# A change to a kernel

A Trainium2 kernel in raw Bass. Each change is traced through the code before it is run; then its result is given, and at the end why.

## The inputs

From the reference program:

~~~python
D_MODEL = 1024
BATCH = 1
SEQ = 512
DEPTH = 2
GRID_W = 64
CTX_LEN = 256
POOL_WINDOWS = (2, 4, 8, 16)
POOL_GROUPS = len(POOL_WINDOWS)
POOL_DIM = D_MODEL // 4
POOL_GROUP_DIM = POOL_DIM // POOL_GROUPS
HG_HEADS = 4
HG_DK = 128
HG_DV = (D_MODEL // 4) // HG_HEADS
HG_QK = HG_HEADS * HG_DK
HG_V = HG_HEADS * HG_DV
HG_CHUNK = 64
MLA_HEADS = 8
MLA_NOPE = 64
MLA_ROPE = 32
MLA_V = (D_MODEL // 2) // MLA_HEADS
MLA_Q_LORA = D_MODEL // 4
MLA_KV_LORA = D_MODEL // 8
MLA_QK = MLA_NOPE + MLA_ROPE
MLA_SCALE = MLA_QK ** -0.5
ROPE_BASE = 10000.0
Q_BLOCK = 128
MIX_DIM = POOL_DIM + HG_V + MLA_HEADS * MLA_V
COL_WIDTHS = (POOL_DIM, HG_QK, HG_QK, HG_QK, HG_V, HG_V, MLA_Q_LORA, MLA_KV_LORA, MLA_ROPE)
IN_DIM = sum(COL_WIDTHS)
COL_SPLITS = tuple(int(s) for s in np.cumsum(COL_WIDTHS)[:-1])
N_GROUPS = 4
EXPERTS_PER_GROUP = 8
N_EXPERTS = N_GROUPS * EXPERTS_PER_GROUP
TOP_K = 2
D_EXPERT = D_MODEL // 2
MOE_BLOCK = 128
ALPHA = (2 * DEPTH) ** 0.25
EPS = 1e-6
~~~

The reference program's inputs, by name, type and shape:

~~~text
x: float32 [1, 512, 1024]
c: float32 [1, 1024]
ctx: float32 [1, 256, 1024]
c_ctx: float32 [1024]
w_mod: float32 [2, 1024, 6144]
b_mod: float32 [2, 6144]
w_in: float32 [2, 1024, 2720]
pool_w: float32 [2, 4, 64, 64]
pool_scale: float32 [2, 256]
hg_lb_logits: float32 [2, 2, 512]
hg_norm_g: float32 [2, 256]
mla_q_norm_g: float32 [2, 256]
mla_w_uq: float32 [2, 256, 768]
mla_kv_norm_g: float32 [2, 128]
mla_w_ukv: float32 [2, 128, 1024]
w_out: float32 [2, 1024, 1024]
ln1_g: float32 [2, 1024]
ln1_b: float32 [2, 1024]
ln2_g: float32 [2, 1024]
ln2_b: float32 [2, 1024]
router_group_w: float32 [2, 1024, 4]
router_group_b: float32 [2, 4]
router_expert_w: float32 [2, 1024, 32]
router_expert_b: float32 [2, 32]
expert_w1: float32 [2, 32, 1024, 512]
expert_w3: float32 [2, 32, 1024, 512]
expert_w2: float32 [2, 32, 512, 1024]
~~~

## The kernel

This version passes the check below. Parts that the changes do not touch are left out, as marked.

~~~python
from contextlib import ExitStack
import numpy as np
import concourse.bass as bass
from concourse import mybir
F32 = mybir.dt.float32
U8 = mybir.dt.uint8
U32 = mybir.dt.uint32
I32 = mybir.dt.int32
ALU = mybir.AluOpType
ACT = mybir.ActivationFunctionType
AX = mybir.AxisListType
P = 128
D = 1024
DC = D // P
SEQ, CTX, DEPTH = 512, 256, 2
LT, CT = SEQ // P, CTX // P
NT = LT + CT
# ... lines 18 to 29 left out
MAXB = 44
SURE_BLOCKS = 2 * LT
ROWS_PER_LAYER = (NT, LT)
# ... lines 33 to 35 left out
SH1, SC1, G1, SH2, SC2, G2 = range(6)
# ... lines 37 to 81 left out
    def tick(self, key=None, by=1):
        self.count += by
        self.book[self.name, key] = self.count
        return self.sem, by
    def at(self, key=None):
        return self.sem, self.book.get((self.name, key), 1)
# ... lines 88 to 103 left out
class Kernel:
    def __init__(self, nc, io, book, ctx):
        self.nc, self.io, self.book = nc, io, book
        sb = lambda name, n, dt=F32: ctx.enter_context(nc.sbuf_tensor(name, [P, n], dt))
        self.x = sb("x", NT * D)[:, :].rearrange("p (t d) -> p t d", t=NT)
        self.feat = sb("feat", DC * NT * P)
        self.w = sb("w", 24576)
        self.tok = sb("tok", NT * TOKW)
        self.scr = sb("scr", 6144)
# ... lines 113 to 119 stand in the diff
        self.small = sb("small", 160)
        self.logits = sb("logits", NT * 36)
        self.gates = sb("gates", 2 * NT)
        self.routei = sb("routei", 256, U32)
        self.psum = ctx.enter_context(nc.psum_tensor("psum", [P, 4096], F32))
        self.h_dram = [nc.dram_tensor(f"h_rows{l}", (ROWS_PER_LAYER[l] * P, D), F32, kind="Internal").ap() for l in range(DEPTH)]
        self.y_dram = nc.dram_tensor("y_rows", (MAXB * P, D), F32, kind="Internal").ap()
        self.row_dram = [nc.dram_tensor(f"row_token{l}", (MAXB * P, 1), U32, kind="Internal").ap() for l in range(DEPTH)]
# ... lines 128 to 130 left out
    def sig(self, name, kind=Signal):
        if name not in self.signals:
            self.signals[name] = kind(self.ctx.enter_context(self.nc.semaphore(name)), name, self.book)
        return self.signals[name]
    def c(self, name):
        o, n = CONST[name]
        return self.const[:, o:o + n]
    def open_slot(self, pe, key):
        n = len(self.slots)
        self.slots.append(key)
        self.book["slot", key] = n % 4
        if n >= 4:
            self.wait_read(pe, self.slots[n - 4])
        return self.slot(key)
    def wait_read(self, pe, key):
        for who in ("psum_read_by_scalar", "psum_read_by_vector"):
            if (who, key) in self.book:
                pe.wait_ge(*self.sig(who).at(key))
    def slot(self, key):
        s = self.book.get(("slot", key), 0)
        return self.psum[:, s * 1024:(s + 1) * 1024]
    def full(self, key):
        return self.sig("psum_full").at(key)
    def ring(self, n, cols=512):
        return self.w[:, (n % 2) * 4096:(n % 2) * 4096 + DC * cols].rearrange("p (c n) -> p c n", c=DC)
# ... lines 156 to 163 left out
    def tokv(self, a, b):
        return self.tok[:, :].rearrange("p (t n) -> p t n", t=NT)[:, :, a:b]
    def row(self, n):
        return self.scr[:, n * D:(n + 1) * D] if n < 6 else self.tok[:, (n - 6) * D:(n - 5) * D]
# ... lines 168 to 170 left out
    def poolw(self):
        return self.w[0:64, 23680:23936]
    def router_w(self):
        return self.tok[:, 6144:6432].rearrange("p (c n) -> p c n", c=DC)
    def router_b(self):
# ... lines 176 to 181 stand in the diff
MOD_ROWS = ((R_G1L, G1, 0), (R_G1C, G1, 1), (R_SC2L, SC2, 0), (R_SH2L, SH2, 0), (R_SC2C, SC2, 1), (R_SH2C, SH2, 1),
            (R_G2L, G2, 0), (R_G2C, G2, 1))
# ... lines 184 to 189 stand in the diff
        return ("mod", l, n)
    if n < RING_OUT:
        s = n - RING_IN
        if s < 3:
            return ("proj", l, s, 3)
        return ("proj", l, s, (ROWS_PER_LAYER[l] if s == 3 else NT) - 1)
    return ("out", l, ROWS_PER_LAYER[l] - 1)
def sync_program(k, sp):
    io, nc = k.io, k.nc
    first = k.sig("first_loads")
    sp.dma_start(k.const[:, :], io["shape_const"]).then_inc(*first.tick("const", 16))
    for s, name in enumerate(("c", "c_ctx")):
        src = io[name] if s else io[name][0, :]
        sp.dma_start(k.cvec[:, :].rearrange("p (c s) -> p c s", s=2)[:, :, s], src.rearrange("(c p) -> p c", p=P),
                     allow_slow_non_contiguous=True).then_inc(*first.tick("c", 16))
    sp.dma_start(k.scr[:, 3072:3072 + 2 * len(LEVELS) * P], io["shape_masks"]).then_inc(*first.tick("masks", 16))
# ... lines 206 to 215 stand in the diff
            src, (a, w) = io["w_in"][l], IN_SLICES[n - RING_IN]
        else:
            src, a, w = io["w_out"][l], 512 * (n - RING_OUT), 512
# ... lines 219 to 230 stand in the diff
        for n in range(RING_IN + 2, RING_OUT):
            load_ring(l, n)
        sp.wait_ge(*k.full(("pool", l, 3)))
        mla_w = k.sig("mla_weights_loaded")
# ... lines 235 to 240 stand in the diff
        sp.wait_ge(*k.sig("psum_read_by_scalar").at(("mixed", l, ROWS_PER_LAYER[l] - 1)))
        for r, name in ((R_LN1G, "ln1_g"), (R_LN1B, "ln1_b"), (R_LN2G, "ln2_g"), (R_LN2B, "ln2_b")):
            sp.dma_start(k.row(r), io[name][l].partition_broadcast(P)).then_inc(*rows.tick(l, 16))
        for name, n, o in (("router_group_w", NG, 0), ("router_expert_w", NE, NG)):
            sp.dma_start(k.router_w()[:, :, o:o + n], io[name][l].rearrange("(c p) n -> p c n", p=P)).then_inc(*rows.tick(l, 16))
        for name, n, o in (("router_group_b", NG, 0), ("router_expert_b", NE, NG)):
            sp.dma_start(k.router_b()[:, o:o + n], io[name][l].partition_broadcast(P)).then_inc(*rows.tick(l, 16))
        for t in range(ROWS_PER_LAYER[l]):
            sp.wait_ge(*k.sig("h2_ready").at((l, t)))
            sp.dma_start(k.h_dram[l][t * P:(t + 1) * P, :], k.w[:, 20480 + (t % 2) * D:20480 + (t % 2 + 1) * D]) \
              .then_inc(*k.sig("h2_stored%d" % (t % 2)).tick((l, t), 16))
        moe_sync(k, sp, l)
    for s in ("out_stored",):
        sp.wait_ge(*k.sig(s).at("all"))
def matmuls(pe, out, pairs):
    for n, (a, b) in enumerate(pairs):
        ins = pe.matmul(out, a, b, start=(n == 0), stop=(n == len(pairs) - 1))
    return ins
def tensor_program(k, pe):
    full = k.sig("psum_full")
    ident = k.c("ident")
    ring_in = [k.sig("ring0_loaded"), k.sig("ring1_loaded")]
# ... lines 263 to 276 stand in the diff
            z = k.scr[:, (t % 2) * D:(t % 2 + 1) * D]
            for c in range(DC):
                ins = pe.transpose(ps[:, c * P:(c + 1) * P], z[:, c * P:(c + 1) * P], ident)
            ins.then_inc(*full.tick(("h", l, t)))
        for s in range(3):
            n = RING_IN + s
            pe.wait_ge(*ring_in[n % 2].at((l, n)))
            w = k.ring(n)
            cuts = ((0, 512), (512, 768)) if s or T == NT else ((0, 512),)
            for hd in range(HEADS_G):
                ps = k.open_slot(pe, ("proj", l, s, hd))
# ... lines 288 to 292 left out
        for s in range(3, 6):
            n = RING_IN + s
            pe.wait_ge(*ring_in[n % 2].at((l, n)))
# ... lines 296 to 316 left out
        pooled = k.feat[0:64, 3072:6144].rearrange("p (g t) -> p g t", g=4)
        for j in range(2):
            ps = k.open_slot(pe, ("poolout", l, j))
# ... lines 320 to 322 left out
            for g in (2 * j, 2 * j + 1):
                for a, b in ((0, 512), (512, 768))[:1 + (T == NT)]:
                    ins = matmuls(pe, ps[64 * (g % 2):64 * (g % 2) + 64, a:b], [(k.poolw()[:, 64 * g:64 * g + 64], pooled[:, g, a:b])])
# ... lines 326 to 332 stand in the diff
                ins = pe.matmul(ps[:, c * P:(c + 1) * P], m[:, v * DC + c, s:s + 1].to_broadcast([P, P]), ident, start=True, stop=True)
            ins.then_inc(*full.tick(("row", l, r)))
        for n in (RING_OUT, RING_OUT + 1):
            pe.wait_ge(*ring_in[n % 2].at((l, n)))
        for n in range(T + 1):
            if n < T:
                ps = k.open_slot(pe, ("out", l, n))
                if n == 0:
                    k.wait_read(pe, ("mixed", l, T - 1))
                for half in range(2):
                    w = k.ring(RING_OUT + half)
                    ins = matmuls(pe, ps[:, half * 512:half * 512 + 512],
                                  [(k.feat_c(c, n * P, (n + 1) * P), w[:, c, :]) for c in range(DC)])
                ins.then_inc(*full.tick(("out", l, n)))
            if n:
# ... lines 348 to 351 left out
                for c in range(DC):
                    ins = pe.transpose(ps[:, c * P:(c + 1) * P], z[:, c * P:(c + 1) * P], ident)
                ins.then_inc(*full.tick(("h2", l, t)))
                ps = k.open_slot(pe, ("logit", l, t))
                k.wait_read(pe, ("h2", l, t))
                h2t = k.w[:, 22528 + (t % 2) * D:22528 + (t % 2 + 1) * D].rearrange("p (c t) -> p c t", c=DC)
                rw = k.router_w()
                ins = matmuls(pe, ps[:, 0:36], [(h2t[:, c, :], rw[:, c, :]) for c in range(DC)])
                ins.then_inc(*full.tick(("logit", l, t)))
        ps = k.open_slot(pe, ("rank", l))
        pe.wait_ge(*k.sig("choices_ready").at(l))
        ch = k.choices(2)
        for t in range(T):
            ins = matmuls(pe, ps[:, t * 32:t * 32 + 32], [(k.c("ones"), ch[:, s, :]) for s in range(t)] + [(k.c("before"), ch[:, t, :])])
# ... lines 366 to 371 stand in the diff
        a, b = {4: (0, 256), 5: (256, 416)}[s]
# ... lines 373 to 383 stand in the diff
        for dr in range(2):
            ps = k.open_slot(pe, ("keys", l, hd, dr))
            pe.wait_ge(*k.sig("decayed").at((l, hd, dr)))
            for c in range(NT):
                ins = pe.transpose(ps[:, c * P:(c + 1) * P], dring(hd * 18 + dr)[:, c, :], ident)
            ins.then_inc(*full.tick(("keys", l, hd, dr)))
            ps = k.open_slot(pe, ("adds", l, hd, dr))
# ... lines 391 to 394 left out
        ps = k.open_slot(pe, ("diag", l, hd))
# ... lines 396 to 398 left out
        for m in range(2 * len(LEVELS)):
            ps = k.open_slot(pe, ("level", l, hd, m))
            pe.wait_ge(*k.sig("decayed").at((l, hd, 4 + m)))
            dz = dring(hd * 18 + 4 + m)
# ... lines 403 to 408 stand in the diff
        for c in range(T):
            terms = [(at[:, c, :], v[:, c, 64 * hd:64 * hd + 64])]
            for dr in range(2):
                n = TURNS[dr].index(c)
# ... lines 413 to 418 stand in the diff
            pe.wait_ge(*k.sig("readout_ready").at(l))
        for j in range(2):
            ins = pe.transpose(ps[:, j * P:(j + 1) * P], k.tokv(C_P, C_P + 256)[:, t, j * P:(j + 1) * P], ident)
        ins.then_inc(*full.tick(("readout", l, t)))
def tensor_attention(k, pe, l):
    full, ident, T = k.sig("psum_full"), k.c("ident"), ROWS_PER_LAYER[l]
# ... lines 425 to 428 left out
    for t in range(NT):
        ps = k.open_slot(pe, ("latent", l, t))
# ... lines 431 to 435 left out
        pe.transpose(ps[:, 2 * P:3 * P], ckv[:, t, :], ident).then_inc(*full.tick(("latent", l, t)))
# ... lines 437 to 447 left out
        ps = k.open_slot(pe, ("kv", l, t))
# ... lines 449 to 490 left out
        ps = k.open_slot(pe, ("mixed", l, t))
# ... lines 492 to 504 left out
def scalar_program(k, act):
    nc = k.nc
    step = k.sig("scalar_step")
    read = k.sig("psum_read_by_scalar")
# ... lines 509 to 512 left out
    def rstd(key, out, log, src, scale=1.0):
# ... lines 514 to 516 left out
    act.wait_ge(*k.sig("first_loads").at("masks"))
    act.activation(k.small[:, 0:16], k.cvec[:, :], ACT.Exp, scale=-1.0).then_inc(*k.sig("c_exp").tick())
    act.wait_ge(*k.sig("bound_gap").at())
# ... lines 520 to 528 stand in the diff
            s = 0 if t < LT else 1
            act.wait_ge(*k.full(("h", l, t)))
            ps = k.slot(("h", l, t))
            for c in range(4):
                ins = act.activation(k.feat_c(c, t * P, (t + 1) * P), ps[:, c * P:(c + 1) * P], ACT.Identity,
                                     scale=m[:, SC1 * DC + c, s:s + 1], bias=m[:, SH1 * DC + c, s:s + 1])
            ins.then_inc(*read.tick(("h", l, t)))
        tmp = lambda n, w: k.scr[:, n * 768:n * 768 + w]
        for s in range(3):
            w = tcols if s == 0 else NT * P
            for hd in range(HEADS_G):
                key = ("proj", l, s, hd)
                if s == 0:
                    act.wait_ge(*k.full(key))
                    if hd:
                        act.wait_ge(*k.sig("psum_read_by_vector").at(("proj", l, s, hd - 1)))
                    act.activation(tmp(0, w), k.slot(key)[:, 0:w], ACT.Exp, scale=-1.0).then_inc(*k.sig("q_exp").tick((l, hd)))
                else:
                    act.wait_ge(*k.sig("psum_read_by_vector").at(key))
# ... lines 548 to 550 left out
        act.wait_ge(*k.sig("y_cleared").at())
        for s, o in ((3, C_P), (4, C_V), (5, C_CQ)):
            for t in range(T if s == 3 else NT):
# ... lines 554 to 556 left out
                act.copy(k.tokv(o + a, o + b)[:, t, :], k.slot(key)[:, a:b]).then_inc(*read.tick(key))
        pooled = k.feat[0:64, 3072:6144].rearrange("p (g t) -> p g t", g=4)
        for g in range(4):
            act.wait_ge(*k.full(("pool", l, g)))
            act.copy(pooled[:, g, 0:tcols], k.slot(("pool", l, g))[0:64, 0:tcols]).then_inc(*read.tick(("pool", l, g)))
# ... lines 562 to 579 left out
        for r, _, _ in MOD_ROWS:
            act.wait_ge(*k.full(("row", l, r)))
            act.copy(k.row(r), k.slot(("row", l, r))).then_inc(*read.tick(("row", l, r)))
# ... lines 583 to 590 left out
        act.activation(k.feat[:, 672:672 + 4 * T], k.feat[:, 672:672 + 4 * T], ACT.Exp).then_inc(*k.sig("group_exp").tick(l))
        act.wait_ge(*k.sig("second_minus_first").at(l))
        act.activation(k.feat[:, 1160:1160 + T], k.feat[:, 1160:1160 + T], ACT.Exp).then_inc(*k.sig("second_exp").tick(l))
        moe_scalar(k, act, l)
# ... lines 595 to 600 stand in the diff
        act.wait_ge(*k.full(("logit", l, t - 2)))
    act.copy(k.w[:, 22528 + (t % 2) * D:22528 + (t % 2 + 1) * D], k.slot(("h2", l, t))).then_inc(*read.tick(("h2", l, t)))
def decay_end(k, l, n):
    hd, m = divmod(n, 18)
    if m < 2:
        return k.full(("keys", l, hd, m))
    if m < 4:
        return k.sig("decayed").at((l, hd, m))
    return k.full(("level", l, hd, m - 4))
# ... lines 610 to 616 stand in the diff
    for dr, x in enumerate((xf, xb)):
        ins = act.activation(k.small[:, SM_END + 24 * dr:SM_END + 24 * dr + 24].rearrange("p (h c) -> p h c", h=HEADS_G), x[:, :, :, P], ACT.Exp)
    ins.then_inc(*k.sig("ends_ready").tick(l))
    def exp(hd, m):
        n = hd * 18 + m
# ... lines 622 to 629 stand in the diff
            src = d[:, 0:c, :]
        act.activation(d[:, 0:c, :], src, ACT.Exp).then_inc(*k.sig("decay_ready").tick((l, hd, m)))
    def keys(hd, dr):
# ... lines 633 to 635 left out
        act.copy(kt, k.slot(("keys", l, hd, dr))[:, 0:768]).then_inc(*read.tick(("keys", l, hd, dr)))
    for hd in range(HEADS_G):
# ... lines 638 to 640 left out
        keys(hd, 0)
        exp(hd, 3)
# ... lines 643 to 648 stand in the diff
def scalar_attention(k, act, l, rstd):
    T = ROWS_PER_LAYER[l]
    read = k.sig("psum_read_by_scalar")
# ... lines 652 to 656 left out
        key = ("latent", l, t)
# ... lines 658 to 662 left out
    for t in range(NT):
# ... lines 664 to 670 left out
        key = ("kv", l, t)
# ... lines 672 to 678 left out
        key = ("kT", l, t)
        act.wait_ge(*k.full(key))
        act.copy(k.mla(1)[:, :, t * P:(t + 1) * P], k.slot(key)[0:QK, :].rearrange("p (h t) -> p h t", h=HEADS_A)).then_inc(*read.tick(key))
# ... lines 682 to 701 left out
        key = ("mixed", l, t)
# ... lines 703 to 705 left out
def vector_program(k, dve):
    step = k.sig("vector_step")
    read = k.sig("psum_read_by_vector")
# ... lines 709 to 723 left out
    link(dve.tensor_scalar(e, e, 1.0, None, ALU.add))
    link(dve.reciprocal(e, e))
    dve.tensor_tensor(k.cvec[:, :], k.cvec[:, :], e, ALU.mult).then_inc(*k.sig("c_ready").tick())
    dve.wait_ge(*k.sig("first_loads").at("masks"))
    link(dve.tensor_copy(k.masks[:, :], k.scr[:, 3072:3072 + 2 * len(LEVELS) * P]))
    dve.wait_ge(*k.sig("x_loaded").at())
    dve.tensor_copy(k.routei[:, 240:240 + NT], k.c("token"))
# ... lines 731 to 737 stand in the diff
        if l:
            dve.wait_ge(*k.sig("moe_done").at(l - 1))
        for dr in range(2):
# ... lines 741 to 756 stand in the diff
                if t >= 2:
                    dve.wait_ge(*k.full(("h", l, t - 2)))
                dve.wait_ge(*k.sig("rstd_ready").at(("h", l, NT - 1)))
                dve.tensor_scalar(k.scr[:, (t % 2) * D:(t % 2 + 1) * D], k.x[:, t, :], mv(k)[:, t, 0:1],
                                  k.stats[:, ST_RSTD + t:ST_RSTD + t + 1], ALU.subtract, ALU.mult).then_inc(*k.sig("z_ready").tick((l, t)))
            if t:
# ... lines 763 to 766 left out
                for c in range(4, 8):
                    ins = dve.tensor_scalar(k.feat_c(c, u * P, (u + 1) * P), ps[:, c * P:(c + 1) * P],
                                            m[:, SC1 * DC + c, s:s + 1], m[:, SH1 * DC + c, s:s + 1], ALU.mult, ALU.add)
                ins.then_inc(*read.tick(("h", l, u)))
        tmp = lambda n, w: k.scr[:, n * 768:n * 768 + w]
        for s in range(3):
            w = tcols if s == 0 else NT * P
            for hd in range(HEADS_G):
# ... lines 775 to 785 left out
                dve.tensor_scalar(tmp(1, w), ps, -Z_MIN, 0.0, ALU.add, ALU.min).then_inc(*read.tick(key))
# ... lines 787 to 802 left out
        dve.wait_ge(*k.sig("psum_read_by_scalar").at(("hgout", l, HEADS_G - 1)))
        link(dve.tensor_tensor(sq, o, o, ALU.mult))
        dve.tensor_reduce(k.small[:, SM_SS:SM_SS + n], k.scr[:, 0:T * 256].rearrange("p (n e) -> p n e", e=DV_G), AX.X, ALU.add) \
           .then_inc(*k.sig("variance_ready").tick(("hg", l)))
        dve.wait_ge(*k.sig("gate_exp").at(l))
        link(dve.tensor_scalar(gs, gs, 1.0, None, ALU.add))
        link(dve.reciprocal(gs, gs))
        link(dve.tensor_tensor(gs, gs, g, ALU.mult))
        dve.wait_ge(*k.sig("rstd_ready").at(("hg", l)))
# ... lines 812 to 817 stand in the diff
        moe_vector(k, dve, l)
        for t in range(T):
            xa, xb = (k.feat[:, n * D:(n + 1) * D] for n in (2 * (t % 2), 2 * (t % 2) + 1))
            dve.wait_ge(*k.sig("y_gathered%d" % (t % 2)).at((l, t)))
            link(dve.tensor_scalar(xb, xb, k.gates[:, NT + t:NT + t + 1], None, ALU.mult))
            link(dve.scalar_tensor_tensor(xa, xa, k.gates[:, t:t + 1], xb, ALU.mult, ALU.add))
            link(dve.tensor_tensor(xa, xa, k.row(R_G2L if t < LT else R_G2C), ALU.mult))
            dve.scalar_tensor_tensor(k.x[:, t, :], k.x[:, t, :], ALPHA, xa, ALU.mult, ALU.add).then_inc(*k.sig("y_used").tick((l, t)))
            dve.wait_ge(*k.sig("y_used").at((l, t)))
            statistics(("post2", l, t), t)
            link(normalise(k.x[:, t, :], ("post2", l, t), t))
# ... lines 829 to 834 stand in the diff
        lg = k.logits[:, 0:16].rearrange("p (l n) -> p l n", l=DEPTH)
        mx, e0, e1, p0 = (k.logits[:, 16 + 8 * n:24 + 8 * n] for n in range(4))
# ... lines 837 to 840 left out
        link(dve.tensor_tensor(mx, e0, e1, ALU.add))
# ... lines 842 to 844 left out
        link(dve.tensor_tensor(e1, p0, e1, ALU.add))
# ... lines 846 to 848 left out
    dve.tensor_scalar(c[:, K_OML:K_OML + 8], c[:, K_LB:K_LB + 8], -1.0, 1.0, ALU.mult, ALU.add)
    link(dve.tensor_scalar(c[:, K_IND:K_IND + 8], c[:, K_LB:K_LB + 8], 0.0, None, ALU.is_equal))
def halves(ap, h):
    return ap.rearrange("p c (b t) -> p c b t", t=2 * h)
# ... lines 853 to 862 stand in the diff
    decayed = k.sig("decayed")
    dve.wait_ge(*k.sig("ends_ready").at(l))
    for hd in range(HEADS_G):
        q, kf, kb = (a[:, hd] for a in arrays)
        for m, (src, out) in enumerate(((kf, None), (kb, None), (q, qd[:, 0]), (q, qd[:, 1]))):
            d = dring(hd * 18 + m)
# ... lines 869 to 873 left out
        for dr in range(2):
            key = ("adds", l, hd, dr)
            dve.wait_ge(*k.full(key))
            for n in range(NT - 1):
                c = TURNS[dr][n]
                add = k.slot(key)[:, c * 64:(c + 1) * 64]
# ... lines 880 to 886 left out
        key = ("diag", l, hd)
        dve.wait_ge(*k.full(key))
        dve.tensor_copy(at[:, 0:T, :], k.slot(key)[:, 0:T * P].rearrange("p (c t) -> p c t", c=T)).then_inc(*read.tick(key))
        for m in range(2 * len(LEVELS) + 1):
            if m < 2 * len(LEVELS):
                h, dr = LEVELS[m // 2], m % 2
                d = halves(dring(hd * 18 + 4 + m)[:, 0:T, :], h)
# ... lines 894 to 898 left out
            if m:
                key = ("level", l, hd, m - 1)
                dve.wait_ge(*k.full(key))
# ... lines 902 to 907 stand in the diff
    small = k.small
    dve.wait_ge(*k.sig("readout_ready").at(l))
    for o, w, n, key in ((C_CQ, 256, T, "cq"), (C_CKV, 128, NT, "ckv")):
# ... lines 911 to 914 left out
        dve.tensor_reduce(small[:, s:s + n], sq, AX.X, ALU.add).then_inc(*k.sig("variance_ready").tick((key, l)))
    for o, w, n, key in ((C_CQ, 256, T, "cq"), (C_CKV, 128, NT, "ckv")):
# ... lines 917 to 919 left out
        ins = dve.tensor_tensor(v, v, small[:, r:r + n].unsqueeze(2).to_broadcast([P, n, w]), ALU.mult)
# ... lines 921 to 934 left out
    for t in range(NT):
        if t < T:
            if t < LT:
                dve.wait_ge(*k.sig("psum_read_by_scalar").at(("q", l, t)))
# ... lines 939 to 944 left out
        dve.tensor_copy(kt[:, :, NOPE:QK], kr.to_broadcast([P, HEADS_A, ROPE])).then_inc(*k.sig("k_roped").tick((l, t)))
# ... lines 946 to 950 left out
    for n in range(len(turns) + 1):
        if n < len(turns):
# ... lines 953 to 957 left out
            if n >= 4:
                dve.wait_ge(*k.sig("psum_read_by_scalar").at(("score", l) + turns[n - 4]))
# ... lines 960 to 962 left out
        if n:
# ... lines 964 to 966 left out
            dve.wait_ge(*k.sig("psum_read_by_scalar").at(("score", l, hd, t)))
            if n >= 5:
                dve.wait_ge(*k.sig("psum_read_by_scalar").at(("pv", l) + turns[n - 5]))
# ... lines 970 to 976 left out
def vector_post_mixer(k, dve, l, link, statistics, normalise):
    T = ROWS_PER_LAYER[l]
    read = k.sig("psum_read_by_vector")
    dve.wait_ge(*k.sig("norm_rows_loaded").at(l))
    dve.wait_ge(*k.sig("psum_read_by_scalar").at(("row", l, R_G2C)))
    def logits(t):
        key = ("logit", l, t)
        dve.wait_ge(*k.full(key))
        dve.tensor_tensor(k.logits[:, 36 * t:36 * t + 36], k.slot(key)[:, 0:36], k.router_b(), ALU.add).then_inc(*read.tick(key))
    for t in range(T):
        ctx = t >= LT
        z = k.w[:, 20480 + (t % 2) * D:20480 + (t % 2 + 1) * D]
        key = ("out", l, t)
# ... lines 990 to 1004 left out
        dve.tensor_tensor(z, z, k.row(R_SH2C if ctx else R_SH2L), ALU.add).then_inc(*k.sig("h2_ready").tick((l, t)))
# ... lines 1006 to 1010 left out
def vector_route(k, dve, l, link):
    T = ROWS_PER_LAYER[l]
    read = k.sig("psum_read_by_vector")
# ... lines 1014 to 1024 left out
    place, prod = (f[:, o:o + 192].rearrange("p (t e) -> p t e", t=NT)[:, 0:T, :] for o in (1280, 1472))
# ... lines 1026 to 1032 left out
        ins = dve.max(gm[:, t, :], gl[:, t, :])
    link(ins)
    dve.tensor_tensor(eg, lg[:, :, 0:NG], gm[:, :, 0:1].to_broadcast([P, T, NG]), ALU.subtract).then_inc(*k.sig("group_logits_ready").tick(l))
    for t in range(T):
        ins = dve.max_index(gi[:, t, :], gm[:, t, :], gl[:, t, :])
# ... lines 1038 to 1045 left out
        ins = dve.max(ev[:, t, :], le[:, t, :])
# ... lines 1047 to 1049 left out
        ins = dve.max_index(ei[:, t, :], ev[:, t, :], le[:, t, :])
# ... lines 1051 to 1053 left out
        ins = dve.tensor_tensor(k.choices(j)[:, 0:T, :], iota.unsqueeze(1).to_broadcast([P, T, NE]), ef[:, :, j:j + 1].to_broadcast([P, T, NE]), ALU.is_equal)
    link(ins)
    dve.tensor_tensor(k.choices(2)[:, 0:T, :], k.choices(0)[:, 0:T, :], k.choices(1)[:, 0:T, :], ALU.add).then_inc(*k.sig("choices_ready").tick(l))
# ... lines 1057 to 1063 left out
    key = ("rank", l)
# ... lines 1065 to 1072 left out
    dve.tensor_tensor(place, rank, base.unsqueeze(1).to_broadcast([P, T, NE]), ALU.add).then_inc(*read.tick(key))
# ... lines 1074 to 1077 left out
        ins = dve.tensor_copy(ri[:, RI_SLOT + NT * j:RI_SLOT + NT * j + T], rows[:, NT * j:NT * j + T])
# ... lines 1079 to 1082 left out
    link(dve.tensor_reduce(by, cmp, AX.X, ALU.add))
    link(dve.tensor_scalar(by, by, float(NE - 1), None, ALU.min))
    dve.tensor_copy(ri[:, RI_TABLE:RI_TABLE + MAXB], by)
    link(dve.tensor_scalar(tn, k.c("pairs"), pend[:, NE - 1:NE], None, ALU.is_lt))
    link(dve.tensor_reduce(tc, tn, AX.X, ALU.add))
    dve.tensor_copy(ri[:, RI_TURNS:RI_TURNS + 1], tc).then_inc(*k.sig("table_ready").tick(l))
    dve.wait_ge(*k.sig("table_ready").at(l))
def pool_program(k, pool):
    io = k.io
    step = k.sig("pool_step")
    cols_in = k.sig("columns_loaded")
    def link(ins):
        ins.then_inc(*step.tick())
# ... lines 1096 to 1101 stand in the diff
                         (c(K_PS, 2), io["pool_scale"][l].rearrange("(j p) -> p j", p=P)),
                         (c(K_HN, 2), io["hg_norm_g"][l].rearrange("(j p) -> p j", p=P)),
                         (c(K_QN, 2), io["mla_q_norm_g"][l].rearrange("(j p) -> p j", p=P)),
                         (c(K_KN, 1), io["mla_kv_norm_g"][l].rearrange("(j p) -> p j", p=P)),
                         (k.logits[:, 8 * l:8 * l + 8], io["hg_lb_logits"][l].rearrange("r (h p) -> p (r h)", p=P))):
            pool.dma_start(dst, src, allow_slow_non_contiguous=True).then_inc(*cols_in.tick(0, 16))
# ... lines 1108 to 1133 stand in the diff
                elif m == 3:
                    ins = pool.tensor_tensor(d[:, 0:T, :], xb[:, 0:T, P:P + 1].to_broadcast([P, T, P]), xb[:, 0:T, 0:P], ALU.subtract)
                else:
# ... lines 1137 to 1140 left out
                    mid = mid.to_broadcast([P, T, P // (2 * h), h])
# ... lines 1142 to 1173 left out
def moe_sync(k, sp, l):
    io = k.io
# ... lines 1176 to 1178 left out
    sp.wait_ge(*k.sig("table_ready").at(l))
    sp.wait_ge(*k.full(("rank", l)))
    for p in range(2):
        sp.wait_ge(*k.sig("h2_stored%d" % p).at((l, T - 2 + (T + p) % 2)))
        sp.sem_inc(gu[p].sem, gu[p].per())
        sp.sem_inc(dn[p].sem, dn[p].per())
    turns = block_turns(k, sp, l)
    with sp.Fori(0, turns) as i:
        for p in range(2):
            e = sp.value_load(k.routei[0:1, bass.ds(i * 2 + (RI_TABLE + p), 1)], min_val=0, max_val=NE - 1)
            sp.wait_ge(*pe.before(("gate_up", p), i))
            for which, name in ((0, "expert_w1"), (1, "expert_w3")):
                sp.dma_start(wbuf(k, p, which), io[name][l, bass.ds(e, 1)].rearrange("e (p c) n -> p (e c n)", p=P)).then_inc(*gu[p].tick(None, 16))
            sp.wait_ge(*pe.before(("down", p), i))
            sp.dma_start(wbuf(k, p, 2), io["expert_w2"][l, bass.ds(e, 1)].rearrange("e (p c) n -> p (e c n)", p=P)).then_inc(*dn[p].tick(None, 16))
    for s in gu + dn:
        s.close()
    if l == DEPTH - 1:
        for t in range(LT):
            sp.wait_ge(*k.sig("x_ready").at((l, t)))
            sp.dma_start(io["out"][0, t * P:(t + 1) * P, :], k.x[:, t, :]).then_inc(*k.sig("out_stored").tick("all", 16))
# ... lines 1200 to 1230 left out
def moe_tensor(k, pe, l):
    ident = k.c("ident")
    sig, act, dve = (lsig(k, n, l) for n in ("moe_tensor", "moe_scalar", "moe_vector"))
    gu, dn = ([lsig(k, "%s_loaded%d_" % (n, p), l) for p in range(2)] for n in ("gate_up", "down"))
    xin = [lsig(k, "rows_gathered%d_" % p, l) for p in range(2)]
    slot = lambda n: k.psum[:, n * 1024:(n + 1) * 1024]
    for key in k.slots[-4:]:
# ... lines 1238 to 1278 left out
def moe_scalar(k, act, l):
    sig, pe, dve = (lsig(k, n, l) for n in ("moe_scalar", "moe_tensor", "moe_vector"))
    stored = [lsig(k, "y_stored%d_" % p, l) for p in range(2)]
    slot = lambda n: k.psum[:, n * 1024:(n + 1) * 1024]
# ... lines 1283 to 1287 left out
    with act.Fori(0, turns) as i:
        for p in range(2):
            act.wait_ge(*pe.now(("x", p), i))
            act.wait_ge(*pe.before(("gate_up", p), i))
            act.copy(k.feat[:, X_T[p]:X_T[p] + D], slot(0)).then_inc(*sig.tick(("x_t", p)))
# ... lines 1293 to 1295 left out
        for p in range(2):
            act.wait_ge(*pe.now(("down", p), i))
            act.wait_ge(*stored[p].before(None, i))
            act.copy(k.feat[:, Y_ROWS[p]:Y_ROWS[p] + 512], slot(3)[:, 0:512]).then_inc(*sig.tick(("y", p)))
            act.wait_ge(*sig.now(("y", p), i))
            act.wait_ge(*dve.now(("y", p), i))
            act.dma_start(k.y_dram.rearrange("(b p) d -> p b d", p=P)[:, bass.ds(i * 2 + p, 1), :],
                          k.feat[:, Y_ROWS[p]:Y_ROWS[p] + D].unsqueeze(1)).then_inc(*stored[p].tick(None, 16))
    for s in [sig] + stored:
        s.close()
def moe_vector(k, dve, l):
    sig, pe, act = (lsig(k, n, l) for n in ("moe_vector", "moe_tensor", "moe_scalar"))
    stored = [lsig(k, "y_stored%d_" % p, l) for p in range(2)]
    slot = lambda n: k.psum[:, n * 1024:(n + 1) * 1024]
    dve.sem_inc(sig.sem, sig.per())
    turns = block_turns(k, dve, l)
    with dve.Fori(0, turns) as i:
        for p in range(2):
            g, u = slot(1 + p)[:, 0:DE], slot(1 + p)[:, 512:512 + DE]
            e, h = k.scr[:, GATE_EXP[p]:GATE_EXP[p] + DE], k.scr[:, HID[p]:HID[p] + DE]
            def silu():
                dve.wait_ge(*act.now(("exp", p), i))
                dve.tensor_scalar(e, e, 1.0, None, ALU.add).then_inc(*sig.tick(("one", p)))
# ... lines 1319 to 1333 left out
def y_copy(k, dve, sig, pe, stored, slot, p, i):
    dve.wait_ge(*pe.now(("down", p), i))
    dve.wait_ge(*stored[p].before(None, i))
    dve.tensor_copy(k.feat[:, Y_ROWS[p] + 512:Y_ROWS[p] + D], slot(3)[:, 512:1024]).then_inc(*sig.tick(("y", p)))
# ... lines 1338 to 1360 left out
def kernel(**inputs):
# ... lines 1362 to 1367 left out
    for _ in range(2):
        nc = bacc.Bacc("TRN2", target_bir_lowering=False, num_devices=1)
        io = {n.removeprefix("in_"): nc.dram_tensor(n, a.shape, mybir.dt.from_np(a.dtype), kind="ExternalInput").ap()
              for n, a in arrays.items()}
        io["out"] = nc.dram_tensor("out", (1, SEQ, D), F32, kind="ExternalOutput").ap()
# ... lines 1373 to 1375 left out
~~~

## The check

Each version is built for the chip and then run in the instruction-level simulator with its race detector on. The run must end, and the outputs must be finite and agree with the reference within bounds. A version can fail by a data race, a semaphore race, a deadlock, NaN or inf, wrong values, a read of memory that it has not written, or a refusal by the build. The simulator fills memory that was never written with NaN and refuses most reads of bytes that still belong to an earlier tile.

## Change 1, to the kernel above

~~~diff
--- before.py
+++ after.py
@@ -113,7 +113,7 @@
         self.const = sb("const", CONSTW)
         self.masks = sb("masks", 2 * len(LEVELS) * P, U8)
         self.cvec = sb("cvec", DC * 2)
-        self.modc = sb("modc", 48 * 2)
+        self.modc = sb("modc", 48 * 2 * DEPTH)
         self.bmod = sb("bmod", 48 * DEPTH)
         self.cols = sb("cols", 32 * DEPTH)
         self.stats = sb("stats", 64)
@@ -176,6 +176,10 @@
         return self.tok[:, 6432:6468]
     def choices(self, n):
         return self.feat[:, n * 192:(n + 1) * 192].rearrange("p (t e) -> p t e", t=NT)
+    def mod(self, l):
+        return self.modc[:, 96 * l:96 * l + 96].rearrange("p (j s) -> p j s", s=2)
+    def mod_row(self, n):
+        return self.scr[0:2, 5632:6144] if n % 2 else self.feat[0:2, 2304:2816]
     def latent(self):
         return self.w[:, 20480:22784].rearrange("p (c t) -> p c t", c=3)
 R_G1L, R_LN1G, R_LN1B, R_G1C, R_SC2L, R_SH2L, R_SC2C, R_SH2C, R_G2L, R_G2C, R_LN2G, R_LN2B = range(12)
@@ -184,6 +188,13 @@
 K_PS, K_HN, K_QN, K_KN, K_LB, K_OML, K_IND = 0, 2, 4, 6, 8, 16, 24
 TURNS = ((4, 5, 0, 1, 2, 3), (5, 4, 3, 2, 1, 0))
 RING_MOD, RING_IN, RING_OUT, RING_N = 0, 12, 18, 20
+RING_ORDER = [(0, n) for n in range(RING_IN)]
+for _l in range(DEPTH):
+    RING_ORDER += [(_l, n) for n in range(RING_IN, RING_OUT)]
+    RING_ORDER += [(_l + 1, n) for n in range(RING_IN) if _l + 1 < DEPTH]
+    RING_ORDER += [(_l, n) for n in range(RING_OUT, RING_N)]
+MOD_LEVELS = (2, 7, 12)
+RING_D = 4
 IN_SLICES = ((I_Q, 512), (I_ZF, 512), (I_ZB, 512), (I_P, 256), (I_V, 512), (I_CQ, 416))
 def last_reader(l, n):
     if n < RING_IN:
@@ -206,10 +217,11 @@
     ring_in = [k.sig("ring0_loaded"), k.sig("ring1_loaded")]
     x_in = k.sig("x_loaded")
     def load_ring(l, n):
-        if n >= 2:
-            sp.wait_ge(*k.full(last_reader(l, n - 2)))
-        elif l:
+        place = RING_ORDER.index((l, n))
+        if l and n in (RING_IN, RING_IN + 1):
             sp.wait_ge(*k.sig("moe_done").at(l - 1))
+        elif place >= 2:
+            sp.wait_ge(*k.full(last_reader(*RING_ORDER[place - 2])))
         if n < RING_IN:
             src, a, w = io["w_mod"][l], 512 * n, 512
         elif n < RING_OUT:
@@ -219,12 +231,14 @@
         sp.dma_start(k.ring(n, w), src.rearrange("(c p) n -> p c n", p=P)[:, :, a:a + w]) \
           .then_inc(*ring_in[n % 2].tick((l, n), 16))
     for l in range(DEPTH):
-        for n in range(2):
-            load_ring(l, n)
         if l == 0:
+            for n in range(2):
+                load_ring(l, n)
             sp.dma_start(k.x[:, 0:LT, :], io["x"][0].rearrange("(t p) d -> p t d", p=P)).then_inc(*x_in.tick(None, 16))
             sp.dma_start(k.x[:, LT:NT, :], io["ctx"][0].rearrange("(t p) d -> p t d", p=P)).then_inc(*x_in.tick(None, 16))
-        for n in range(2, RING_IN + 2):
+            for n in range(2, RING_IN):
+                load_ring(l, n)
+        for n in range(RING_IN, RING_IN + 2):
             load_ring(l, n)
         sp.wait_ge(*k.sig("psum_read_by_vector").at(("h", l, 0)))
         sp.dma_start(k.scr[:, 3072:3072 + 20 * P], io["shape_bands"]).then_inc(*k.sig("bands_loaded").tick(l, 16))
@@ -235,6 +249,9 @@
         sp.dma_start(k.scr[:, 3072:4608].rearrange("p (c n) -> p c n", c=2),
                      io["mla_w_uq"][l].rearrange("(c p) n -> p c n", p=P)).then_inc(*mla_w.tick(l, 16))
         sp.dma_start(k.scr[:, 4608:5632], io["mla_w_ukv"][l]).then_inc(*mla_w.tick(l, 16))
+        if l + 1 < DEPTH:
+            for n in range(RING_IN):
+                load_ring(l + 1, n)
         for n in range(RING_OUT, RING_N):
             load_ring(l, n)
         rows = k.sig("norm_rows_loaded")
@@ -263,14 +280,13 @@
     pe.wait_ge(*k.sig("first_loads").at("masks"))
     for l in range(DEPTH):
         T = ROWS_PER_LAYER[l]
-        pe.wait_ge(*k.sig("c_ready").at())
-        cv = k.cvec[:, :].rearrange("p (c s) -> p c s", s=2)
-        for n in range(RING_IN):
-            pe.wait_ge(*ring_in[n % 2].at((l, n)))
-            w, ps = k.ring(n), k.open_slot(pe, ("mod", l, n))
-            for j in range(4):
-                ins = matmuls(pe, ps[:, 2 * j:2 * j + 2], [(w[:, c, j * P:(j + 1) * P], cv[:, c, :]) for c in range(DC)])
-            ins.then_inc(*full.tick(("mod", l, n)))
+        if l == 0:
+            pe.wait_ge(*k.sig("c_ready").at())
+            for n in range(RING_IN + 1):
+                if n < RING_IN:
+                    tensor_mod(k, pe, l, n)
+                if n:
+                    tensor_mod_columns(k, pe, l, n - 1)
         for t in range(NT):
             ps = k.open_slot(pe, ("h", l, t))
             pe.wait_ge(*k.sig("z_ready").at((l, t)))
@@ -326,7 +342,7 @@
             ins.then_inc(*full.tick(("poolout", l, j)))
         tensor_hgrn(k, pe, l)
         tensor_attention(k, pe, l)
-        m = k.modc[:, :].rearrange("p (j s) -> p j s", s=2)
+        m = k.mod(l)
         for r, v, s in MOD_ROWS:
             ps = k.open_slot(pe, ("row", l, r))
             for c in range(DC):
@@ -366,6 +382,17 @@
         ins = matmuls(pe, ps[:, 512:544], [(k.c("ones"), ch[:, s, :]) for s in range(T)])
         ins.then_inc(*full.tick(("rank", l)))
         moe_tensor(k, pe, l)
+def tensor_mod(k, pe, l, n):
+    pe.wait_ge(*k.sig("ring%d_loaded" % (n % 2)).at((l, n)))
+    w, ps = k.ring(n), k.open_slot(pe, ("mod", l, n))
+    cv = k.cvec[:, :].rearrange("p (c s) -> p c s", s=2)
+    matmuls(pe, ps[0:2, 0:512], [(cv[:, c, :], w[:, c, :]) for c in range(DC)]).then_inc(*k.sig("psum_full").tick(("mod", l, n)))
+def tensor_mod_columns(k, pe, l, n):
+    ps = k.open_slot(pe, ("modcol", l, n))
+    k.wait_read(pe, ("mod", l, n))
+    for j in range(4):
+        ins = pe.transpose(ps[:, 2 * j:2 * j + 2], k.mod_row(n)[:, j * P:(j + 1) * P], k.c("ident")[0:2, 0:2])
+    ins.then_inc(*k.sig("psum_full").tick(("modcol", l, n)))
 def token_cut(l, s, t):
     a, b = 0, IN_SLICES[s][1]
     if ROWS_PER_LAYER[l] <= t:
@@ -373,11 +400,11 @@
     return a, b
 def tensor_hgrn(k, pe, l):
     full, ident, T = k.sig("psum_full"), k.c("ident"), ROWS_PER_LAYER[l]
-    dring = lambda n: k.scr[:, (n % 3) * 768:(n % 3) * 768 + 768].rearrange("p (c t) -> p c t", c=NT)
+    dring = lambda n: k.scr[:, (n % RING_D) * 768:(n % RING_D + 1) * 768].rearrange("p (c t) -> p c t", c=NT)
     kt = k.feat[:, 3072:3840].rearrange("p (c t) -> p c t", c=NT)
     st = k.feat[:, 3840:4608].rearrange("p (d c e) -> p d c e", d=2, c=NT)
     qd = k.feat[:, 4608:6144].rearrange("p (d c t) -> p d c t", d=2, c=NT)
-    at = k.scr[:, 2304:3072].rearrange("p (c t) -> p c t", c=NT)
+    at = k.feat[:, 1536:2304].rearrange("p (c t) -> p c t", c=NT)
     q, kf, kb = (k.hg(n).rearrange("p h (c t) -> p h c t", c=NT) for n in range(3))
     v = k.tokv(C_V, C_V + 256)
     for hd in range(HEADS_G):
@@ -403,6 +430,11 @@
             for c in range(T):
                 ins = pe.matmul(ps[:, c * P:(c + 1) * P], dz[:, c, :], dz[:, c, :], start=True, stop=True)
             ins.then_inc(*full.tick(("level", l, hd, m)))
+            if m in MOD_LEVELS and l + 1 < DEPTH:
+                n = 3 * hd + MOD_LEVELS.index(m)
+                if n:
+                    tensor_mod_columns(k, pe, l + 1, n - 1)
+                tensor_mod(k, pe, l + 1, n)
         ps = k.open_slot(pe, ("hgout", l, hd))
         k.wait_read(pe, ("adds", l, hd, 1))
         k.wait_read(pe, ("level", l, hd, 2 * len(LEVELS) - 1))
@@ -413,6 +445,8 @@
                 terms += [(qd[:, dr, c, :], st[:, dr, n, :])] if n else []
             ins = matmuls(pe, ps[:, c * 64:(c + 1) * 64], terms)
         ins.then_inc(*full.tick(("hgout", l, hd)))
+    if l + 1 < DEPTH:
+        tensor_mod_columns(k, pe, l + 1, RING_IN - 1)
     for t in range(T):
         ps = k.open_slot(pe, ("readout", l, t))
         if t == 0:
@@ -520,9 +554,12 @@
     act.activation(k.logits[:, 24:40], k.logits[:, 24:40], ACT.Exp).then_inc(*k.sig("bound_exp").tick())
     for l in range(DEPTH):
         T = ROWS_PER_LAYER[l]
-        m = k.modc[:, :].rearrange("p (j s) -> p j s", s=2)
+        m = k.mod(l)
         col = lambda n: k.cols[:, 32 * l + n:32 * l + n + 1]
         tcols = T * P
+        if l == 0:
+            for n in range(RING_IN):
+                scalar_mod(k, act, l, n)
         rstd(("h", l, NT - 1), k.stats[:, ST_RSTD:ST_RSTD + NT], k.stats[:, ST_LOG:ST_LOG + NT], mv(k)[:, :, 1])
         act.wait_ge(*k.sig("mod_ready").at(l))
         for t in range(NT):
@@ -595,6 +632,11 @@
         for t in range(T):
             one = lambda o: k.stats[:, o + t:o + t + 1]
             rstd(("post2", l, t), one(ST_RSTD), one(ST_LOG), mv(k)[:, t, 1:2])
+def scalar_mod(k, act, l, n):
+    act.wait_ge(*k.full(("mod", l, n)))
+    if n >= 2:
+        act.wait_ge(*k.full(("modcol", l, n - 2)))
+    act.copy(k.mod_row(n), k.slot(("mod", l, n))[0:2, 0:512]).then_inc(*k.sig("psum_read_by_scalar").tick(("mod", l, n)))
 def h2_copy(k, act, l, t, read):
     act.wait_ge(*k.full(("h2", l, t)))
     if t >= 2:
@@ -610,7 +652,7 @@
 def scalar_hgrn(k, act, l, link):
     T = ROWS_PER_LAYER[l]
     read = k.sig("psum_read_by_scalar")
-    dring = lambda n: k.scr[:, (n % 3) * 768:(n % 3) * 768 + 768].rearrange("p (c t) -> p c t", c=NT)
+    dring = lambda n: k.scr[:, (n % RING_D) * 768:(n % RING_D + 1) * 768].rearrange("p (c t) -> p c t", c=NT)
     xf, xb = k.prefix(0), k.prefix(1)
     kt = k.feat[:, 3072:3840]
     act.wait_ge(*k.sig("head_done").at((l, 2, HEADS_G - 1)))
@@ -622,8 +664,8 @@
         d = dring(n)
         c = NT if m < 2 else T
         if m in (1, 2):
-            if n >= 3:
-                act.wait_ge(*decay_end(k, l, n - 3))
+            if n >= RING_D:
+                act.wait_ge(*decay_end(k, l, n - RING_D))
             src = xb[:, hd, 0:c, 0:P] if m == 1 else xf[:, hd, 0:c, 1:P + 1]
         else:
             act.wait_ge(*k.sig("gap_ready").at((l, hd, m)))
@@ -643,6 +685,9 @@
         keys(hd, 1)
         for m in range(4, 18):
             exp(hd, m)
+            for i, level in enumerate(MOD_LEVELS):
+                if l + 1 < DEPTH and m - 4 == min(level + 2, 13):
+                    scalar_mod(k, act, l + 1, 3 * hd + i)
         act.wait_ge(*k.full(("hgout", l, hd)))
         act.copy(k.tokv(64 * hd, 64 * hd + 64)[:, 0:T, :], k.slot(("hgout", l, hd))[:, 0:T * 64].rearrange("p (t n) -> p t n", t=T)) \
            .then_inc(*read.tick(("hgout", l, hd)))
@@ -731,7 +776,7 @@
     for l in range(DEPTH):
         T = ROWS_PER_LAYER[l]
         tcols = T * P
-        m = k.modc[:, :].rearrange("p (j s) -> p j s", s=2)
+        m = k.mod(l)
         col = lambda n: k.cols[:, 32 * l + n:32 * l + n + 1]
         for t in range(NT):
             statistics(("h", l, t), t)
@@ -741,16 +786,9 @@
             dve.memset(k.prefix(dr)[:, :, :, 0:1], 0.0)
         lower_bound(k, dve, l, link)
         dve.wait_ge(*k.sig("columns_loaded").at(l))
-        for n in range(RING_IN):
-            key = ("mod", l, n)
-            dve.wait_ge(*k.full(key))
-            b = k.bmod[:, 48 * l + 4 * n:48 * l + 4 * n + 4].unsqueeze(2).to_broadcast([P, 4, 2])
-            dve.tensor_tensor(m[:, 4 * n:4 * n + 4, :], k.slot(key)[:, 0:8].rearrange("p (j s) -> p j s", s=2), b, ALU.add) \
-               .then_inc(*read.tick(key))
-        dve.wait_ge(*read.at(("mod", l, RING_IN - 1)))
-        for v in (SC1, SC2):
-            ins = dve.tensor_scalar(m[:, v * DC:(v + 1) * DC, :], m[:, v * DC:(v + 1) * DC, :], 1.0, None, ALU.add)
-        ins.then_inc(*k.sig("mod_ready").tick(l))
+        if l == 0:
+            for n in range(RING_IN):
+                vector_mod(k, dve, l, n)
         dve.wait_ge(*k.sig("mod_ready").at(l))
         for t in range(NT + 1):
             if t < NT:
@@ -812,6 +850,8 @@
         gs4, rs = gs.rearrange("p t (h e) -> p t h e", e=DV_G), k.small[:, SM_RS:SM_RS + n].rearrange("p (t h) -> p t h", t=T)
         link(dve.tensor_tensor(gs4, gs4, rs.unsqueeze(3).to_broadcast([P, T, HEADS_G, DV_G]), ALU.mult))
         dve.tensor_tensor(o, o, gs, ALU.mult).then_inc(*k.sig("readout_ready").tick(l))
+        if l + 1 < DEPTH:
+            vector_mod(k, dve, l + 1, RING_IN - 1)
         vector_attention(k, dve, l, link)
         vector_post_mixer(k, dve, l, link, statistics, normalise)
         vector_route(k, dve, l, link)
@@ -829,6 +869,17 @@
             link(dve.tensor_tensor(k.x[:, t, :], k.x[:, t, :], k.row(R_LN2G), ALU.mult))
             dve.tensor_tensor(k.x[:, t, :], k.x[:, t, :], k.row(R_LN2B), ALU.add).then_inc(*k.sig("x_ready").tick((l, t)))
         dve.wait_ge(*k.sig("x_ready").at((l, T - 1)))
+def vector_mod(k, dve, l, n):
+    key, m, read = ("modcol", l, n), k.mod(l), k.sig("psum_read_by_vector")
+    dve.wait_ge(*k.full(key))
+    b = k.bmod[:, 48 * l + 4 * n:48 * l + 4 * n + 4].unsqueeze(2).to_broadcast([P, 4, 2])
+    dve.tensor_tensor(m[:, 4 * n:4 * n + 4, :], k.slot(key)[:, 0:8].rearrange("p (j s) -> p j s", s=2), b, ALU.add) \
+       .then_inc(*read.tick(key))
+    if n == RING_IN - 1:
+        dve.wait_ge(*read.at(key))
+        for v in (SC1, SC2):
+            ins = dve.tensor_scalar(m[:, v * DC:(v + 1) * DC, :], m[:, v * DC:(v + 1) * DC, :], 1.0, None, ALU.add)
+        ins.then_inc(*k.sig("mod_ready").tick(l))
 def lower_bound(k, dve, l, link):
     if l == 0:
         dve.wait_ge(*k.sig("columns_loaded").at(0))
@@ -853,10 +904,10 @@
 def vector_hgrn(k, dve, l, link):
     T = ROWS_PER_LAYER[l]
     read = k.sig("psum_read_by_vector")
-    dring = lambda n: k.scr[:, (n % 3) * 768:(n % 3) * 768 + 768].rearrange("p (c t) -> p c t", c=NT)
+    dring = lambda n: k.scr[:, (n % RING_D) * 768:(n % RING_D + 1) * 768].rearrange("p (c t) -> p c t", c=NT)
     st = k.feat[:, 3840:4608].rearrange("p (d c e) -> p d c e", d=2, c=NT)
     qd = k.feat[:, 4608:6144].rearrange("p (d c t) -> p d c t", d=2, c=NT)
-    at = k.scr[:, 2304:3072].rearrange("p (c t) -> p c t", c=NT)
+    at = k.feat[:, 1536:2304].rearrange("p (c t) -> p c t", c=NT)
     arrays = [k.hg(n).rearrange("p h (c t) -> p h c t", c=NT) for n in range(3)]
     ends = k.small[:, SM_END:SM_END + 48].rearrange("p (d h c) -> p d h c", d=2, h=HEADS_G)
     masks = k.masks[:, :].rearrange("p (m t) -> p m t", t=P)
@@ -902,6 +953,9 @@
                 dve.wait_ge(*read.at(("level", l, hd, m - 2) if m > 1 else ("diag", l, hd)))
                 dve.copy_predicated(at[:, 0:T, :], masks[:, m - 1, :].unsqueeze(1).to_broadcast([P, T, P]),
                                     k.slot(key)[:, 0:T * P].rearrange("p (c t) -> p c t", c=T)).then_inc(*read.tick(key))
+                n = 3 * hd + (MOD_LEVELS.index(m - 1) if m - 1 in MOD_LEVELS else 0)
+                if l + 1 < DEPTH and m - 1 in MOD_LEVELS and n:
+                    vector_mod(k, dve, l + 1, n - 1)
 def vector_attention(k, dve, l, link):
     T = ROWS_PER_LAYER[l]
     read = k.sig("psum_read_by_vector")
@@ -1096,6 +1150,8 @@
         pool.wait_ge(*step.last())
     def col(dst, src):
         pool.dma_start(dst, src, allow_slow_non_contiguous=True)
+    def pool_weights(l):
+        pool.dma_start(k.poolw().rearrange("p (g d) -> p g d", g=4), io["pool_w"][l].rearrange("g c d -> c g d")).then_inc(*cols_in.tick(l, 16))
     for l in range(DEPTH):
         c = lambda o, n: k.cols[:, 32 * l + o:32 * l + o + n]
         for dst, src in ((k.bmod[:, 48 * l:48 * l + 48], io["b_mod"][l].rearrange("(j p) -> p j", p=P)),
@@ -1108,26 +1164,28 @@
     pool.memset(k.routei[:, RI_ROWS:RI_ROWS + MAXB], 0).then_inc(*k.sig("rows_zero").tick())
     pool.memset(k.tok[:, 0:D], 0.0).then_inc(*k.sig("rows_zero").tick())
     pool.wait_ge(*k.sig("rows_zero").at())
-    pool.dma_start(k.y_dram.rearrange("(b p) d -> p b d", p=P)[:, SURE_BLOCKS:MAXB, :],
-                   k.tok[:, 0:D].unsqueeze(1).to_broadcast([P, MAXB - SURE_BLOCKS, D])).then_inc(*k.sig("y_cleared").tick(None, 16))
     for l in range(DEPTH):
         pool.dma_start(k.row_dram[l].rearrange("(b p) o -> p (b o)", p=P), k.routei[:, RI_ROWS:RI_ROWS + MAXB],
                        allow_slow_non_contiguous=True).then_inc(*k.sig("rows_cleared").tick(None, 16))
     pool.wait_ge(*k.sig("rows_cleared").at())
+    pool_weights(0)
+    pool.wait_ge(*k.full(("mod", 0, RING_IN - 1)))
+    pool.dma_start(k.y_dram.rearrange("(b p) d -> p b d", p=P)[:, SURE_BLOCKS:MAXB, :],
+                   k.tok[:, 0:D].unsqueeze(1).to_broadcast([P, MAXB - SURE_BLOCKS, D])).then_inc(*k.sig("y_cleared").tick(None, 16))
     for l in range(DEPTH):
         T = ROWS_PER_LAYER[l]
         if l:
             pool.wait_ge(*k.sig("moe_done").at(l - 1))
-        pool.dma_start(k.poolw().rearrange("p (g d) -> p g d", g=4), io["pool_w"][l].rearrange("g c d -> c g d")).then_inc(*cols_in.tick(l, 16))
+            pool_weights(l)
         gap = k.sig("gap_ready")
-        dring = lambda n: k.scr[:, (n % 3) * 768:(n % 3) * 768 + 768].rearrange("p (c t) -> p c t", c=NT)
+        dring = lambda n: k.scr[:, (n % RING_D) * 768:(n % RING_D + 1) * 768].rearrange("p (c t) -> p c t", c=NT)
         pool.wait_ge(*k.sig("head_done").at((l, 2, HEADS_G - 1)))
         for hd in range(HEADS_G):
             xf, xb = (k.prefix(dr)[:, hd] for dr in range(2))
             for m in (0, 3) + tuple(range(4, 18)):
                 n = hd * 18 + m
-                if n >= 3:
-                    pool.wait_ge(*decay_end(k, l, n - 3))
+                if n >= RING_D:
+                    pool.wait_ge(*decay_end(k, l, n - RING_D))
                 d = dring(n)
                 if m == 0:
                     ins = pool.tensor_tensor(d, xf[:, :, P:P + 1].to_broadcast([P, NT, P]), xf[:, :, 1:P + 1], ALU.subtract)
~~~

### Trace

1. Hunks in order.
 - `modc` goes from 96 to 192 words. `mod(l)` and `mod_row(n)` are new: scr[0:2, 5632:6144] for odd n, feat[0:2, 2304:2816] for even n.
 - `RING_ORDER`, `MOD_LEVELS` and `RING_D = 4` are new, and `load_ring` waits by place in the order.
 - SP loads layer 1's twelve mod slices after layer 0's MLA weights.
 - PE: mod is now a [2,512] product plus four transposes. Layer 1's runs inside layer 0's HGRN.
 - `dring` has 4 places (scr 0:3072), and `at` moves to feat 1536:2304.
 - ACT gets `scalar_mod`, and DVE gets `vector_mod` on slot ("modcol", l, n).
 - Pool: `pool_weights(0)` is issued before the y clear, which now waits for `("mod", 0, 11)`.

2. Space. `modc` grows by 96*4 = 384 bytes per partition. `TOKW` and `CONSTW` are left out, so the total cannot be formed.

3. Ring order. Places 0..11 are (0,0..11), 12..17 are (0,12..17), 18..29 are (1,0..11), 30..31 are (0,18),(0,19), 32..37 are (1,12..17) and 38..39 are (1,18),(1,19). Every run has even length, so place parity equals n parity, and `RING_ORDER[place - 2]` is the previous user of the same half. SP issues in exactly this order.
 - (1,0) waits for `("proj", 0, 4, NT-1)`, (1,1) for proj slice 5, (1,2) for `("mod",1,0)`, (0,18) for `("mod",1,10)` and (0,19) for `("mod",1,11)`.
 - (1,12) and (1,13) wait for `moe_done`, and (1,14) waits for the reader of (1,12).
 - A later load on a half starts only after its predecessor's reader has finished, so two in-flight DMAs do not share a count. The Trainium skill's DMA page warns of exactly that sharing.

4. Is the ring half free during HGRN? The old code loaded (0,18) and (0,19) into the same bytes at this point, waiting only on proj readers. The new loads come after the same readers.

5. Mod product. `matmuls(pe, ps[0:2, 0:512], [(cv[:, c, :], w[:, c, :])...])` has stationary [128,2] and moving [128,512], giving [2,512] in one 2 KiB bank. That is legal under the one-bank rule of the Trainium skill's PSUM page. Slice n holds w_mod columns 512n..512n+511.
 The transpose takes in [2,128] with identity [2,2] and gives [128,2] at columns 2j..2j+1. Partition p of column 2j+s is therefore element 512n+128j+p of row s, which is what `"p (j s)"` with `4*n` expects. Four starts in one bank clear only bits, and nothing accumulates there. The ACT copy reads partitions 0:2, all written.

6. Layer 0 prologue. PE order is mod0, mod1, col0, mod2, col1, ..., mod11, col10, col11. Col0 waits for ACT's read of mod0, col1 (slot index 4) waits for mod0's read, and col2 (index 6) waits for DVE's read of col0. `scalar_mod(2)` waits for full col0, which PE issues before mod2. DVE reaches `vector_mod` after `columns_loaded.at(0)`.
 Does that count include something blocked? `cols_in.tick(0,16)` is last raised by `pool_weights(0)`, issued before Pool's wait on `("mod",0,11)`. No cycle. ACT runs `scalar_mod` before rstd, and DVE needs rstd only after mod_ready, so that order also closes.

7. Y clear. It reads tok[:, 0:D] later than before. ACT's first tok copies still follow `act.wait_ge(*k.sig("y_cleared").at())`. Layer 0's mod 11 does not depend on the clear.

8. HGRN slots, head 0, counting from level 0 = index 0: l1 1, l2 2, mod0 3, l3..l7 4..8, col0 9, mod1 10, l8..l12 11..15, col1 16, mod2 17, l13 18, hgout 19, next keys 20.
 - mod0 waits for the diag read.
 - l6 (7) waits for mod0's ACT read. That copy stands after exp of level 4, whose gap needs only full l0. The copy itself needs mod0, issued after l2. Open.
 - l10 (13) waits for col0's DVE read. `vector_mod` stands after the copy of level 7, and col0 itself waits for index 5 (l4), already read.
 - l11 (14) waits for mod1's read. ACT does it after exp of level 9, whose gap needs l5.
 - keys (20) waits for col1's read, done after level 12's copy. The following adds slot (21) waits for mod2's read, done after exp 13 and before ACT's wait for hgout.

9. Could ACT sitting in `scalar_mod(1)` starve PE? It holds back exp 10. PE needs l7 to reach mod1, and l7 needs decayed 7, for which exp 7 is already done. SP supplies ring (1,1) with no wait on ACT. `scalar_mod(2)` comes after exp 13, so l12 and l13 are supplied.

10. Last head: n = 11 is issued after level 12, and col11 after hgout. Col11's slot waits for col10's read, made after level 12's copy. Readout slots 0..3 wait for mod11, l13, hgout and col11. `vector_mod(11)` follows the `readout_ready` increment, so PE's wait for readout_ready does not cycle with it. Indices 0..10 are taken at n-1 inside the loop and 11 afterwards, so all 48 columns are written. The `+1.0` pass follows `dve.wait_ge(*read.at(key))`, whose count covers all DVE reads before it. Layer 1's ACT waits on `mod_ready`, and its PE reads come after `z_ready`.

11. Staging rows. `scalar_mod(n)` waits for full col(n-2), the last reader of the same row.
 - Even row: feat_c readers of the projections precede mod0 in PE order, and MATMULs complete in program order by the Trainium skill's TensorE page. The h copy of block 0 waits for full ("h",0,0), after every col.
 - Odd row: first masks end at 3072+1792 = 4864, bands at 5632 and MLA weights at 5632. The row starts at 5632, so it touches none. `row(5)` covers it later, after full ("row",...). Attention on DVE follows full col11.

12. `at` at feat 1536:2304. The first DVE write waits for full diag, after the projections on PE. The next head's write waits for the next diag, after hgout. It ends where the even row begins, and kt starts at 3072. Where poolout and readout land in feat is left out; printed lines show no writer there while `at` lives.

13. `dring` with four places. Every changed wait uses n-4, the place's previous user. n=3 (Pool) now writes scr 2304:3072 without a decay_end wait, but after `head_done`, the same guard under which n=0 overwrites tmp(0). Pool m=4 waits for full keys0, m=5 for keys1, and m=6,7 for decayed 2,3. In the next head n=18 waits for n=14 (level 10), n=19,20 for levels 11,12 and n=21 for level 13. DVE's qd writes need exp(hd+1, 2), which ACT issues after full hgout of the previous head, so the looser ring does not expose qd. The tmp lines of the last head are partly left out.

14. PSUM between layers. PE's first access in layer 1 is now ("h",1,0), behind `z_ready(1,0)`, which DVE raises after `moe_done`. Dropping the mod block therefore loses no guard.

15. Forecast. No fault is met on the printed lines. The riskiest new access is the even mod row in feat beside `at`, held by `act.wait_ge(*k.full(("modcol", l, n - 2)))` and by PE order before the readout slots. The remaining doubt lies in left-out users of feat 1536:3072 and scr 2304:3072. The version is expected to pass.

Verdict before the run: it passes the check (chance of passing: 83 in 100).

### Result

The version passed the check.

## Why change 1 passed

A near version deadlocked:

~~~text
DeadlockException: Deadlock detected!
simulate(): machine quiescent with 55 timeline(s) still parked — deadlock:
  core 0 I-10876: parked on SemWait { wait: SyncWait { sync_type: semaphore, id: 100, ant_name: Some("psum_full"), wait_mode: sem_ge_imm, wait_value: Some(22), wait_reg: None }, receive_overhead_ns: 8 }
  core 0 I-11527: parked on SemWait { wait: SyncWait { sync_type: semaphore, id: 100, ant_name: Some("psum_full"), wait_mode: sem_ge_imm, wait_value: Some(4), wait_reg: None }, receive_overhead_ns: 0 }
[cut]
~~~

From that version to this one:

~~~diff
--- before.py
+++ after.py
@@ -1151,4 +1151,6 @@
     def col(dst, src):
         pool.dma_start(dst, src, allow_slow_non_contiguous=True)
+    def pool_weights(l):
+        pool.dma_start(k.poolw().rearrange("p (g d) -> p g d", g=4), io["pool_w"][l].rearrange("g c d -> c g d")).then_inc(*cols_in.tick(l, 16))
     for l in range(DEPTH):
         c = lambda o, n: k.cols[:, 32 * l + o:32 * l + o + n]
@@ -1167,4 +1169,5 @@
                        allow_slow_non_contiguous=True).then_inc(*k.sig("rows_cleared").tick(None, 16))
     pool.wait_ge(*k.sig("rows_cleared").at())
+    pool_weights(0)
     pool.wait_ge(*k.full(("mod", 0, RING_IN - 1)))
     pool.dma_start(k.y_dram.rearrange("(b p) d -> p b d", p=P)[:, SURE_BLOCKS:MAXB, :],
@@ -1174,5 +1177,5 @@
         if l:
             pool.wait_ge(*k.sig("moe_done").at(l - 1))
-        pool.dma_start(k.poolw().rearrange("p (g d) -> p g d", g=4), io["pool_w"][l].rearrange("g c d -> c g d")).then_inc(*cols_in.tick(l, 16))
+            pool_weights(l)
         gap = k.sig("gap_ready")
         dring = lambda n: k.scr[:, (n % RING_D) * 768:(n % RING_D + 1) * 768].rearrange("p (c t) -> p c t", c=NT)
~~~

The easiest place to break was Pool's new `pool.wait_ge(*k.full(("mod", 0, RING_IN - 1)))`. `at(key)` returns the last count booked under that key. The layer 0 `pool_w` load ticks `columns_loaded` with key 0, so `columns_loaded.at(0)` includes it. DVE waits on that count in `lower_bound` and again before `vector_mod`. This version issues `pool_weights(0)` before Pool's wait, which keeps the load outside the cycle.

In the near version the load stood after the wait. `psum_full` counts mod0 = 1, mod1 = 2, col0 = 3, mod2 = 4, and mod n = 2n from there, so mod11 = 22. The parked wait for 22 is Pool's. DVE waits for Pool's load. ACT likely waits for `bound_gap` before its layer loop; the line that raises it is left out. Without `scalar_mod(0)`, PE stops at col0, with the count at 2. The wait for 4 is then likely SP's load of ring (0,4), which needs mod2.

The rule comes from the code: a count that DVE waits for must not include a load that Pool issues only after PE work depending on what DVE does behind that wait. The message bears it out. A chip would hang in the near version too (not run).

The trace in hindsight. The forecast was right. Step 6 decided it: it asked whether `columns_loaded.at(0)` includes something blocked, and closed it with `pool_weights(0)` "issued before Pool's wait". It named only the wait before `vector_mod`; the one in `lower_bound`, and ACT's wait on `bound_gap` ahead of `scalar_mod`, belong to the same cycle. The slot indices in steps 6, 8 and 10 recount correctly. Step 8 ended one item with "Open", the copy of mod0; it closes because PE issues mod0 (index 3) before l6 (index 7). Steps 12 and 13 rested on left-out lines about feat and the tmp places; the pass settles those doubts for the checker.

To carry over. When a change puts a new wait into an engine's queue, list every DMA issued behind it and check whether any shares a keyed semaphore count that the awaited work itself needs.
